# A change to a kernel

A Trainium2 kernel in raw Bass. Each change is traced through the code before it is run; then its result is given, and at the end why.

## The inputs

From the reference program:

~~~python
D_MODEL = 1024
BATCH = 1
SEQ = 1024
DEPTH = 1
DEC_BATCH = 8
DEC_SEQ = 16
PAST_LEN = 1024
CHUNK = 64
D_MIX = D_MODEL
D_ATTN = D_MIX // 2
D_POOL = D_MIX - D_ATTN
HEAD_DIM = 64
N_Q_HEADS = D_ATTN // HEAD_DIM
N_KV_HEADS = 2
Q_PER_KV = N_Q_HEADS // N_KV_HEADS
D_KV = N_KV_HEADS * HEAD_DIM
WINDOW = 128
WIN_CHUNKS = WINDOW // CHUNK
ROPE_THETA = 10000.0
POOL_WINDOWS = (2, 4, 8, 16)
N_POOL_GROUPS = len(POOL_WINDOWS)
POOL_GROUP = D_POOL // N_POOL_GROUPS
POOL_HIST = max(POOL_WINDOWS) - 1
D_IN = D_ATTN + 2 * D_KV + D_ATTN + D_POOL + D_POOL
LN_EPS = 1e-5
DN_ALPHA = (2 * DEPTH) ** 0.25
DN_BETA = (8 * DEPTH) ** -0.25
NEG_INF = -1e30
kernel_name = "hybrid_swa_sink_pool_streaming_step"
_drawn_inputs = setup_inputs
def setup_inputs(seed: int = 0) -> dict:
    key = jax.random.key(seed)
    ks = jax.random.split(key, 16)
    f32 = jnp.float32
    rows = min(WINDOW, PAST_LEN)
    nrm = lambda k, s, sc: jax.random.normal(k, s, f32) * sc
    w_in = nrm(ks[7], (DEPTH, D_MODEL, D_IN), D_MODEL ** -0.5)
    v0 = D_ATTN + D_KV
    w_in = w_in.at[:, :, v0:v0 + D_KV].multiply(DN_BETA)
    return {
        "x_prompt": nrm(ks[0], (BATCH, SEQ, D_MODEL), 1.0),
        "x_sample": nrm(ks[1], (DEC_BATCH, DEC_SEQ, D_MODEL), 1.0),
        "cache_k": nrm(ks[2], (DEPTH, DEC_BATCH, rows, N_KV_HEADS, HEAD_DIM), 1.0),
        "cache_v": nrm(ks[3], (DEPTH, DEC_BATCH, rows, N_KV_HEADS, HEAD_DIM), DN_BETA),
        "state_pool": nrm(ks[4], (DEPTH, DEC_BATCH, POOL_HIST, D_POOL), 1.0),
        "c_prompt": nrm(ks[5], (BATCH, D_MODEL), 1.0),
        "c_sample": nrm(ks[6], (DEC_BATCH, D_MODEL), 1.0),
        "w_ada": nrm(ks[8], (DEPTH, D_MODEL, 3 * D_MODEL), 0.5 * D_MODEL ** -0.5),
        "b_ada": nrm(ks[9], (DEPTH, 3 * D_MODEL), 0.02),
        "w_in": w_in,
        "attn_sinks": nrm(ks[10], (DEPTH, N_Q_HEADS), 0.5),
        "w_pool": nrm(ks[11], (DEPTH, N_POOL_GROUPS, POOL_GROUP, POOL_GROUP), POOL_GROUP ** -0.5),
        "pool_scale": 1.0 + nrm(ks[12], (DEPTH, D_POOL), 0.1),
        "w_out": nrm(ks[13], (DEPTH, D_MIX, D_MODEL), DN_BETA * D_MIX ** -0.5),
        "ln_g": 1.0 + nrm(ks[14], (DEPTH, D_MODEL), 0.05),
        "ln_b": nrm(ks[15], (DEPTH, D_MODEL), 0.02),
    }
def setup_inputs(seed=0):
    import zlib
    import numpy as np
    out = dict(_drawn_inputs(seed))
    spreads = {}
    factors = {'state_pool': 5.01, 'attn_sinks': 8.0, 'pool_scale': 8.0, 'ln_b': 2.869}
    for name, (base, spread) in spreads.items():
        noise = np.random.default_rng([zlib.crc32(name.encode()), seed]).standard_normal(out[name].shape)
        drawn = base * np.exp(spread * noise) if base else spread * noise
        out[name] = __import__('jax').numpy.asarray(drawn.astype(out[name].dtype))
    for name, factor in factors.items():
        out[name] = (out[name] * factor).astype(out[name].dtype)
    return out
~~~

## The kernel

This version passes the check below. Parts that the changes do not touch are left out, as marked.

~~~python
import concourse.bass as bass
from concourse import mybir
import numpy as np
F32 = mybir.dt.float32
F32R = mybir.dt.float32r
ALU = mybir.AluOpType
ACT = mybir.ActivationFunctionType
AX = mybir.AxisListType
P = 128
D = 1024
SEQ = 1024
NSEQ = 8
LS = 16
TOK = SEQ + NSEQ * LS
KT = D // P
TILES = TOK // P
NCH = 3
CW = TOK // NCH
PW2 = SEQ - 2 * CW
HD = 64
QB = 64
NQ = 16
WIN = 128
# ... lines 24 to 27 left out
EPS = 1e-5
SCALE = HD ** -0.5
# ... lines 30 to 36 stand in the diff
GROUPS = [3, 2, 1, 0]
U_BLK = [10 + 2 * GROUPS.index(g) for g in range(4)]
# ... lines 39 to 45 stand in the diff
        units += [("k", 0, c), ("v", 0, c)]
    units += [("ga", j, c) for j in range(4) for c in range(NCH)]
# ... lines 48 to 62 left out
UNITS = unit_list()
NU = len(UNITS)
BLOCK_OF = {"k": [K_BLK], "v": [V_BLK], "ga": GA_BLK, "q": Q_BLK, "u": U_BLK, "gp": GP_BLK}
def block_of(n):
    kind, j, _ = UNITS[n]
    return BLOCK_OF[kind][j] if kind in BLOCK_OF else None
LAST_UNIT = {block_of(n): n for n in range(NU) if block_of(n) is not None}
FIRST_UNIT = {block_of(n): n for n in reversed(range(NU)) if block_of(n) is not None}
LAST_PROJ = max(LAST_UNIT.values())
FREED_BY_ACT = ("v", "u", "r")
def freed_count(n):
    act = UNITS[n][0] in FREED_BY_ACT
    return act, sum((UNITS[m][0] in FREED_BY_ACT) == act for m in range(n + 1))
def count(kinds, n):
    return sum(UNITS[m][0] in kinds for m in range(n + 1))
def unit_index(kind, j, c):
    return UNITS.index((kind, j, c))
# ... lines 80 to 90 stand in the diff
    nk = min(i + 1, 3) * QB
    return min(nk, WIN), max(nk - WIN, 0)
# ... lines 93 to 95 left out
NEW = WIN - QB
OUTPUTS = [(t, 512 * half, 512) for t in range(TILES) for half in range(2)]
OUTPUTS[-1:] = [(TILES - 1, 512, 256), (TILES - 1, 768, 256)]
# ... lines 99 to 105 stand in the diff
                histT, ln_g, ln_b, ident_d, sel_d, ebc_d, brow_d, cos_d, sin_d,
                y_out, kT_out, vT_out, upT_out, usT_out, kcT_out, vc_out):
    top = [nc.sbuf_base + 31 & ~31]
    def place(name, shape, dt=F32, at=None):
        size = 4
        for s in shape[1:]:
            size *= s
        if at is None:
            at = top[0]
            top[0] = (at + size + 31) & ~31
        return nc.alloc_sbuf_tensor_at(name, shape, dt, offset=at)
    def region(size):
        at = top[0]
        top[0] = (at + size + 31) & ~31
        return at
    r_h = region(2 * KT * TOK * 4)
    h_hi = place("h_hi", [P, KT, TOK], F32R, at=r_h)
    h_lo = place("h_lo", [P, KT, TOK], F32R, at=r_h + KT * TOK * 4)
# ... lines 124 to 141 stand in the diff
    vT = place("vT", [P, TOK], at=r_p)
# ... lines 143 to 149 stand in the diff
    rt2 = place("rt2", [P, 2, CW], at=r_u + 2 * CW * 4)
    cosT = place("cosT", [P, TOK], at=r_u + 4 * CW * 4)
# ... lines 152 to 157 left out
    w_raw = place("w_raw", [P, RAW, KT, P])
# ... lines 159 to 168 left out
    w_hi = place("w_hi", [P, 2, KT, P], F32R, at=r_hl)
    w_lo = place("w_lo", [P, 2, KT, P], F32R, at=r_hl + 2 * KT * P * 4)
    m_hi = place("m_hi", [P, 2, KT, P], F32R, at=r_hl)
    m_lo = place("m_lo", [P, 2, KT, P], F32R, at=r_hl + 2 * KT * P * 4)
    part = place("part", [P, 2, 512])
# ... lines 174 to 176 left out
    ident = place("ident", [P, P])
# ... lines 178 to 181 left out
    cpad = place("cpad", [P, KT, 32])
    bT = place("bT", [P, 24])
    shT = place("shT", [P, KT, 9])
    s1T = place("s1T", [P, KT, 9])
# ... lines 186 to 195 left out
    rstd = place("rstd", [P, 2 * TILES])
    nmr = place("nmr", [P, 2 * TILES])
# ... lines 198 to 207 left out
    proj_ps = nc.alloc_psum_tensor("proj_ps", [P, 3, 512], F32)
    s_ps = nc.alloc_psum_tensor("s_ps", [P, 2, 512], F32)
    t_ps = nc.alloc_psum_tensor("t_ps", [P, 2, 512], F32)
    o_ps = nc.alloc_psum_tensor("o_ps", [P, 512], F32)
    sem = nc.alloc_semaphore
# ... lines 213 to 219 stand in the diff
    ld_hist = sem("ld_hist"); ld_ln = sem("ld_ln")
    ld_xf = [sem(f"ld_xf{i}") for i in range(2)]
    st_y = [sem(f"st_y{i}") for i in range(2)]
# ... lines 223 to 235 stand in the diff
        return slice(CW * c, CW * (c + 1))
# ... lines 237 to 243 stand in the diff
        def _(sp):
            sp.dma_start(cT[:], cT_d).then_inc(ld_c, 16)
# ... lines 246 to 265 stand in the diff
            def load_kv(p):
                pair = slice(2 * p, 2 * p + 2)
                sp.dma_start(Ks[:, p], kcT[pair].rearrange("s p t -> p s t")).then_inc(ld_kv[p], 16)
                sp.dma_start(Vs[:, p], vc[pair].rearrange("s p d -> p s d")).then_inc(ld_kv[p], 16)
# ... lines 270 to 278 left out
            def store_u(s):
                g = GROUPS[s]
# ... lines 281 to 318 stand in the diff
            load_w(6)
            load_w(7)
            load_w(8)
            sp.wait_ge(rope_done, NCH)
            sp.dma_start(kT_out, kT[:, SEQ - WIN:TOK]).then_inc(st_k, 16)
            sp.wait_ge(act_free, NCH)
            sp.dma_start(vT_out, vT[:, SEQ - WIN:TOK]).then_inc(st_v, 16)
# ... lines 326 to 352 left out
            sp.wait_ge(unit_done, LAST_PROJ + 1)
            sp.dma_start(lnG[:], ln_g.to_broadcast([P, D])).then_inc(ld_ln, 16)
# ... lines 355 to 361 stand in the diff
                sp.dma_start(xf[:, t % 2, :], x_all[t]).then_inc(ld_xf[t % 2], 16)
# ... lines 363 to 365 left out
            last = TILES - 1
# ... lines 367 to 377 left out
        def _(pe):
            def ada(a, slices=range(KT)):
                if a < 4:
                    w = wada[a]
                else:
                    w = wada_late
# ... lines 384 to 398 stand in the diff
                pe.wait_ge(ada_evac, a + 1)
                if a:
                    pe.wait_ge(mod_done, a)
# ... lines 402 to 428 stand in the diff
                    dd = sB if j % 2 == 0 else sA
                    mm = pe.matmul(bank[:, 0:CW], wp[:, j, :], dd[:, cols(c)], start=True, stop=True)
                elif kind == "r":
                    pe.wait_ge(ld_brow, 16)
                    mm = pe.matmul(bank[:], ebc[:, j, :], part[:, c, :], start=True, stop=True)
# ... lines 434 to 462 stand in the diff
                    if m < 4:
                        c = 4 * m + i
                        w = P if c < NQ - 1 else QB
                        mm = pe.transpose(t_ps[0:w, m % 2, P * i:P * (i + 1)], vT[:, QB * c:QB * c + w], ident[:])
                    else:
                        t0 = SEQ + LS * (4 * (m - 4) + i)
                        mm = pe.transpose(t_ps[0:NEW + LS, m % 2, P * i:P * (i + 1)], vT[:, t0 - NEW:t0 + LS], ident[:])
# ... lines 470 to 570 left out
            def output(ms, k):
                for m in ms:
# ... lines 573 to 576 left out
                    pe.matmul(o, m_hi[:, t % 2, k, :], wo_lo[:, k, w], start=False, stop=False)
# ... lines 578 to 612 stand in the diff
                for i in SLOTS.get(n, []):
                    slot(i)
            pe.wait_ge(mhi_done, 1)
            pe.wait_ge(mlo_v, 1)
            wait_bank(NU)
            wait_bank(NU + 1)
# ... lines 619 to 624 left out
            for m in range(2, len(OUTPUTS)):
# ... lines 626 to 631 left out
                else:
                    pe.wait_ge(g_done, m - 2)
# ... lines 634 to 637 left out
        @block.scalar
# ... lines 639 to 660 stand in the diff
                    act.wait_ge(unit_done, LAST_UNIT[b - 2] + 1)
                act.activation(w_hi[:, b % 2], w_raw[:, b % RAW], ACT.Copy).then_inc(whi_done, 1)
            def evac_unit(n):
                kind, j, c = UNITS[n]
# ... lines 665 to 719 left out
            def mixed_high(t):
                act.wait_ge(mix_done, 2 * t + 2 if t < TILES - 1 else NSTEP)
                act.wait_ge(dve_free, freed_count(unit_index("z", GROUPS[3], t // 3))[1])
                if t >= 2:
                    act.wait_ge(y_done, 2 * (t - 1))
                act.activation(m_hi[:, t % 2], mixed[:, :, P * t:P * (t + 1)], ACT.Copy).then_inc(mhi_done, 1)
# ... lines 726 to 761 stand in the diff
            after = {7: 4, 11: 5}
            for n in range(6, NU):
# ... lines 764 to 787 left out
        def _(dve):
            steps = [0]
            def link(ins):
                steps[0] += 1
                ins.then_inc(dve_step, 1)
                dve.wait_ge(dve_step, steps[0])
            def stats(t, src):
                b = t % 2
                dve.bn_stats(bnst[:, b, 0:6], src[:, 0:512])
                link(dve.bn_stats(bnst[:, b, 6:12], src[:, 512:1024]))
                mean_var(t)
            def mean_var(t, pieces=2):
                b = t % 2
                link(dve.bn_aggr(mv[:, b, :], bnst[:, b, 0:6 * pieces]))
# ... lines 802 to 850 stand in the diff
                if kind in ("v", "u", "r"):
                    return
                if kind in ("k", "q"):
# ... lines 854 to 870 left out
                    last = dve.tensor_tensor(qP[:, nq * c:nq * c + pw // QB, j, :], a, b, ALU.add)
                    if c == 2:
                        a, b = (x[:, r, pw:CW].rearrange("p (s t) -> p s t", t=LS) for x in (rt1, rt2))
                        last = dve.tensor_tensor(qS[:, :, j, :], a, b, ALU.add)
                    last.then_inc(rope_done, 1)
                elif kind in ("ga", "gp"):
# ... lines 877 to 884 stand in the diff
                    dve.wait_ge(unit_done, n + 1)
                    dve.wait_ge(dve_free, freed_count(unit_index("gp", j, c))[1])
                    dst = mixed[:, 4 + j, cols(c)]
                    dve.scalar_tensor_tensor(dst, src, psc2[:, j:j + 1], dst, ALU.mult, ALU.mult).then_inc(dve_free, 1)
# ... lines 889 to 964 left out
            dve.memset(mhalf[:], -0.5).then_inc(consts_v, 1)
            dve.wait_ge(thc_done, 1)
            dve.scalar_tensor_tensor(cpad[:, :, 0:9], thc[:], 1.0, cT[:], ALU.add, ALU.mult).then_inc(c_done, 1)
            for m in range(HIST):
                last = dve.memset(invc[:, m:m + 1], 1.0 / (m + 1))
            link(last)
# ... lines 971 to 1009 stand in the diff
                if n == 9:
# ... lines 1011 to 1014 left out
                kind, j, c = UNITS[n]
# ... lines 1016 to 1029 left out
            for m, (t, w0, n) in enumerate(OUTPUTS):
                row = 0 if t < TILES - 1 else 1
                w = slice(w0, w0 + n)
                r = yr[:, t % 2, w]
                dve.wait_ge(y_done, m + 1)
# ... lines 1035 to 1041 stand in the diff
                dve.wait_ge(g_done, m + 1)
                dve.wait_ge(ld_xf[t % 2], 16 * (t // 2 + 1))
                dve.scalar_tensor_tensor(r, xf[:, t % 2, w], ALPHA, r, ALU.mult, ALU.add).then_inc(r_done, 1)
                dve.wait_ge(r_done, m + 1)
                size = 512 if t < TILES - 1 else 256
                for c in range(w0 // size, (w0 + n) // size):
                    last = dve.bn_stats(bnst[:, (TILES + t) % 2, 6 * c:6 * c + 6], yr[:, t % 2, size * c:size * (c + 1)])
# ... lines 1049 to 1062 left out
        def _(pool):
            steps = [0]
            def link(ins):
                steps[0] += 1
                ins.then_inc(pool_step, 1)
                pool.wait_ge(pool_step, steps[0])
            def inv_std(t):
                pool.wait_ge(stats_done, t + 1)
                power = pool.tensor_tensor(rstd[:, t:t + 1], veps[:, t:t + 1], mhalf[:], ALU.pow)
                if t < TILES:
                    link(power)
                    power = pool.tensor_tensor(nmr[:, t:t + 1], nmu[:, t:t + 1], rstd[:, t:t + 1], ALU.mult)
                power.then_inc(rstd_done, 1)
# ... lines 1076 to 1086 stand in the diff
                    pool.wait_ge(rope_done, 15)
                    link(pool.memset(uext[:, 0:HIST], 0.0))
                pool.wait_ge(act_free, freed_count(unit_index("u", g, 1 + part))[1])
# ... lines 1090 to 1094 left out
                for m in range(g + 1):
# ... lines 1096 to 1098 left out
                    ins = pool.tensor_tensor(dst[:, a:b], src[:, a:b], src[:, a - lag:b - lag], ALU.add)
# ... lines 1100 to 1103 left out
                    ins.then_inc(sum_done, 1)
            pool.wait_ge(consts_v, 1)
# ... lines 1106 to 1122 stand in the diff
                w_low(b)
# ... lines 1124 to 1138 left out
def projection_columns():
    perm = head_dims()
    pair = [np.r_[HD * j:HD * (j + 1), HD * (4 + j):HD * (5 + j)] for j in range(4)]
    qpair = [np.r_[HD * j + perm, HD * (4 + j) + perm] for j in range(4)]
    k = 512 + np.r_[perm, HD + perm]
    v = 640 + np.arange(P)
# ... lines 1145 to 1150 stand in the diff
    inv = (10000.0 ** (-np.arange(half) / half)).astype(np.float32)
    ang = (inv[:, None] * pos[None, :]).astype(np.float64)
# ... lines 1153 to 1156 left out
    ident = np.eye(P, dtype=np.float32)
# ... lines 1158 to 1167 left out
def kernel(x_prompt, x_sample, cache_k, cache_v, state_pool, c_prompt, c_sample, w_ada, b_ada, w_in, attn_sinks, w_pool,
# ... lines 1169 to 1171 left out
    A = np.asarray
    cos, sin, ident, sel, ebc = tables()
# ... lines 1174 to 1178 left out
    pair = np.concatenate([np.r_[HD * j:HD * (j + 1), HD * (4 + j):HD * (5 + j)] for j in range(4)])
    arrays = {
# ... lines 1181 to 1187 stand in the diff
        "pscale_d": A(pool_scale)[0].reshape(4, P).T,
        "sinkp_d": np.repeat(sinks.reshape(4, 2).T, QB, axis=0),
        "sinks_d": np.tile(np.repeat(sinks.reshape(2, 4).T, LS, axis=0), (2, 1)),
# ... lines 1191 to 1221 left out
~~~

## The check

Each version is built for the chip and then run in the instruction-level simulator with its race detector on. The run must end, and the outputs must be finite and agree with the reference within bounds. A version can fail by a data race, a semaphore race, a deadlock, NaN or inf, wrong values, a read of memory that it has not written, or a refusal by the build. The simulator fills memory that was never written with NaN and refuses most reads of bytes that still belong to an earlier tile.

## Change 1, to the kernel above

~~~diff
--- before.py
+++ after.py
@@ -30,7 +30,6 @@
 UE = HIST + SEQ
 UW = UE + NSEQ * (HIST + LS)
 UB = (UW + 7) // 8 * 8
-ADA = [0, 2, 1, 3, 4, 5]
 K_BLK, V_BLK = 0, 1
 GA_BLK = [2, 3, 4, 5]
 Q_BLK = [6, 7, 8, 9]
@@ -39,7 +38,7 @@
 GP_BLK = [11 + 2 * GROUPS.index(g) for g in range(4)]
 NBLK = 18
 RAW = 4
-XS = 6
+HX = 5
 def unit_list():
     units = []
     for c in range(NCH):
@@ -80,11 +79,15 @@
 GATES = [n for n in range(NU) if UNITS[n][0] in ("ga", "gp")]
 PLACES = [n for n in range(28, LAST_PROJ) if block_of(n) is not None] + [NU - 1] + [NU + m for m in range(1, 2 * TILES)]
 SLOTS = {PLACES[4 * s // 3]: [s] for s in range(NSTEP + 2)}
-H_ORDER = [(c, g) for pair in ((0, 1), (2, 3)) for c in range(2) for g in pair] + [(2, g) for g in range(4)]
-POOL_LOW = [(0, 0), (0, 2), (1, 2), (2, 0), (2, 2)]
-EARLY = 3
-def low_count(c, g):
-    return sum((x in POOL_LOW) == ((c, g) in POOL_LOW) for x in H_ORDER[:H_ORDER.index((c, g)) + 1])
+T_ORDER = [("p", c, k) for c in range(2) for k in range(4)] + [("p", c, k) for a in (4, 6) for c in range(2) for k in (a, a + 1)]
+T_ORDER += [("s", 2, 0)] + [("p", 2, k) for k in range(4)] + [("s", 2, 1)] + [("p", 2, k) for k in range(4, KT)]
+HI_ORDER = T_ORDER[:16] + [T_ORDER[m] for m in (17, 16, 18, 19, 20, 22, 21, 23, 24, 25)]
+LOW_ORDER = [x for x in T_ORDER if x[0] == "p"]
+SPARE_UNIT = 2
+BANK_BEFORE = {5: 3, 6: 0}
+DVE_LOW = 3
+def hi_count(x):
+    return HI_ORDER.index(x) + 1
 def keys_of(i):
     if i >= NQ:
         return WIN, LS
@@ -99,7 +102,7 @@
 POOL_WO = (3, 4)
 def wo_low_count(k):
     same = sum((x in POOL_WO) == (k in POOL_WO) for x in range(k + 1))
-    return NBLK + same if k in POOL_WO else same
+    return NBLK - DVE_LOW + same if k in POOL_WO else same
 def seconds(i):
     return sum(keys_of(s)[1] > 0 for s in range(i + 1))
 def hybrid_step(nc, x_all, cT_d, bT_d, w_ada, w_in, w_out, w_pool, pscale_d, sinkp_d, sinks_d, kcT, vc, kc_tail, vc_tail,
@@ -124,18 +127,18 @@
     wo_hi = place("wo_hi", [P, KT, D], F32R, at=r_h)
     wo_lo = place("wo_lo", [P, KT, D], F32R, at=r_h + KT * TOK * 4)
     r_mx = region(KT * TOK * 4)
-    xnT = place("xnT", [P, KT, TOK], at=r_mx)
+    xs = place("xs", [P, TILES, D], at=r_mx)
     mixed = place("mixed", [P, KT, TOK], at=r_mx)
     r_q = region(4 * TOK * 4)
     qP = place("qP", [P, NQ, 4, QB], at=r_q)
     qS = place("qS", [P, NSEQ, 4, LS], at=r_q + NQ * 4 * QB * 4)
-    xs = place("xs", [P, XS, D], at=r_q)
     wada_late = place("wada_late", [P, KT, 512], at=r_q)
-    wada = [place(f"wada{i}", [P, KT, 512], at=r_h + o * TOK * 4) for i, o in enumerate((0, KT, KT // 2, KT + KT // 2))]
-    r_a = top[0]
+    wada = [place(f"wada{i}", [P, KT, 512], at=at) for i, at in enumerate((r_h, r_h + KT // 2 * TOK * 4, r_h + 3 * KT // 2 * TOK * 4, r_q))]
+    r_v = top[0]
     Vc = place("Vc", [P, NQ, P])
+    hx = place("hx", [P, HX, CW], at=r_v)
+    assert HX * CW <= (NQ - 1) * P
     r_p = top[0]
-    assert r_q + XS * D * 4 <= r_p
     Pb = place("Pb", [P, 2, 4, 192])
     PT1 = place("PT1", [P, 512])
     PT2 = place("PT2", [P, 512])
@@ -143,7 +146,9 @@
     r_k = top[0]
     kT = place("kT", [P, TOK])
     th = place("th", [P, 2, CW])
+    r_ks = top[0]
     Ks = place("Ks", [P, NSP, 2, WIN])
+    hs = place("hs", [P, 2, KT // 2, P], at=r_ks)
     Vs = place("Vs", [P, NSP, 2, P])
     r_u = region(3 * UB * 4)
     rt1 = place("rt1", [P, 2, CW], at=r_u)
@@ -213,7 +218,7 @@
     ld_c = sem("ld_c"); ld_id = sem("ld_id"); ld_small = sem("ld_small"); ld_cs = sem("ld_cs"); ld_brow = sem("ld_brow")
     ld_ada = [[sem(f"ld_ada{i}_{h}") for h in range(2)] for i in range(4)]
     ld_late = sem("ld_late")
-    ld_x = [sem(f"ld_x{i}") for i in range(XS)]
+    ld_x = [sem(f"ld_x{i}") for i in range(TILES)]
     ld_w = [sem(f"ld_w{i}") for i in range(RAW)]
     ld_wo = [sem(f"ld_wo{k}") for k in range(KT)]
     ld_kv = [sem(f"ld_kv{i}") for i in range(NSP)]
@@ -223,13 +228,13 @@
     st_u = sem("st_u"); st_misc = sem("st_misc"); st_k = sem("st_k"); st_v = sem("st_v")
     ada_done = sem("ada_done"); sel_done = sem("sel_done"); xt_done = sem("xt_done"); unit_done = sem("unit_done")
     vt_done = sem("vt_done"); s_done = sem("s_done"); t_done = sem("t_done"); pv_done = sem("pv_done"); y_done = sem("y_done")
-    thc_done = sem("thc_done"); xn_done = sem("xn_done"); ada_evac = sem("ada_evac"); xte_hi = sem("xte_hi")
+    thc_done = sem("thc_done"); xn_done = sem("xn_done"); ada_evac = sem("ada_evac"); hs_done = sem("hs_done")
     hhi_done = sem("hhi_done"); whi_done = sem("whi_done"); act_free = sem("act_free"); th_done = sem("th_done")
     exp_done = sem("exp_done"); es_done = sem("es_done"); pt1_done = sem("pt1_done"); mhi_done = sem("mhi_done")
-    dve_step = sem("dve_step"); c_done = sem("c_done"); stats_done = sem("stats_done"); xte_lo = sem("xte_lo"); mod_done = sem("mod_done")
+    dve_step = sem("dve_step"); c_done = sem("c_done"); stats_done = sem("stats_done"); mod_done = sem("mod_done")
     hx_done = sem("hx_done"); hlo_v = sem("hlo_v"); dve_free = sem("dve_free"); rope_done = sem("rope_done")
     d_done = sem("d_done"); max_done = sem("max_done"); p_done = sem("p_done"); pt2_done = sem("pt2_done"); mix_done = sem("mix_done")
-    vte_done = sem("vte_done"); mlo_v = sem("mlo_v"); mlo_p = sem("mlo_p"); r_done = sem("r_done"); g_done = sem("g_done"); wlo_v = sem("wlo_v"); consts_v = sem("consts_v")
+    vte_done = sem("vte_done"); mlo_v = sem("mlo_v"); mlo_p = sem("mlo_p"); r_done = sem("r_done"); g_done = sem("g_done"); wlo_v = sem("wlo_v"); wlo_e = sem("wlo_e"); consts_v = sem("consts_v")
     pool_step = sem("pool_step"); rstd_done = sem("rstd_done"); wlo_done = sem("wlo_done"); hlo_p = sem("hlo_p"); sum_done = sem("sum_done")
     yb_done = sem("yb_done")
     def cols(c):
@@ -237,7 +242,12 @@
     def w_out_raw(k):
         return wo_raw[:, (NBLK + k) % RAW, :] if k < RAW else wo_rest[:, k - RAW, :]
     def unit_bank(n):
-        return s_ps[:, 0, :] if n == EARLY else proj_ps[:, n % 3, :]
+        return s_ps[:, 0, :] if n == SPARE_UNIT else proj_ps[:, 2 if n == SPARE_UNIT + 1 else n % 3, :]
+    def w_low_done(eng, b):
+        if b < DVE_LOW:
+            eng.wait_ge(wlo_e, b + 1)
+        else:
+            eng.wait_ge(wlo_done, b - DVE_LOW + 1)
     block = nc.Block()
     with block as block:
         @block.sync
@@ -246,20 +256,18 @@
             def load_ada(a):
                 for h in range(2):
                     k = slice(KT // 2 * h, KT // 2 * (h + 1))
-                    sp.dma_start(wada[a][:, k, :], w_ada[ADA[a]][:, k, :]).then_inc(ld_ada[a][h], 16)
+                    sp.dma_start(wada[a][:, k, :], w_ada[a][:, k, :]).then_inc(ld_ada[a][h], 16)
             def load_x(t):
-                if t >= XS:
-                    sp.wait_ge(xt_done, 2 * (t - XS + 1))
-                sp.dma_start(xs[:, t % XS, :], x_all[t]).then_inc(ld_x[t % XS], 16)
+                sp.dma_start(xs[:, t, :], x_all[t]).then_inc(ld_x[t], 16)
             def load_w(b):
                 if b >= RAW:
                     sp.wait_ge(whi_done, b - RAW + 1)
-                    sp.wait_ge(wlo_done, b - RAW + 1)
+                    w_low_done(sp, b - RAW)
                 sp.dma_start(w_raw[:, b % RAW], w_in[b]).then_inc(ld_w[b % RAW], 16)
             def load_w_out(k):
                 if k < RAW:
                     sp.wait_ge(whi_done, NBLK + k - RAW + 1)
-                    sp.wait_ge(wlo_done, NBLK + k - RAW + 1)
+                    w_low_done(sp, NBLK + k - RAW)
                 elif k == RAW:
                     sp.wait_ge(s_done, NQ)
                 sp.dma_start(w_out_raw(k), w_out[k]).then_inc(ld_wo[k], 16)
@@ -281,38 +289,38 @@
                 sp.wait_ge(act_free, freed_count(unit_index("u", g, NCH - 1))[1])
                 sp.dma_start(upT_out[g], uext[:, UE - HIST:UE]).then_inc(st_u, 16)
                 sp.dma_start(usT_out[g], samples_u()[:, :, LS:HIST + LS]).then_inc(st_u, 16)
-            load_ada(0)
             load_x(0)
+            load_x(1)
+            load_x(2)
             sp.dma_start(ident[:], ident_d).then_inc(ld_id, 16)
             sp.dma_start(sel[:], sel_d).then_inc(ld_id, 16)
             sp.dma_start(bT[:], bT_d).then_inc(ld_id, 16)
-            load_x(1)
-            load_x(2)
-            load_ada(1)
+            load_ada(0)
             load_w(0)
             load_w(1)
+            load_ada(1)
             load_x(3)
             load_x(4)
             load_x(5)
+            load_ada(2)
+            load_ada(3)
             load_x(6)
             load_x(7)
             load_x(8)
-            load_ada(2)
-            load_ada(3)
+            load_w(2)
             sp.dma_start(cosT[:], cos_d).then_inc(ld_cs, 16)
             sp.dma_start(sinT[:], sin_d).then_inc(ld_cs, 16)
-            load_w(2)
+            load_w(3)
             sp.dma_start(ebc[:], ebc_d).then_inc(ld_small, 16)
             sp.dma_start(wp[:], w_pool).then_inc(ld_small, 16)
             sp.dma_start(psc[:], pscale_d).then_inc(ld_small, 16)
             sp.dma_start(skp[:], sinkp_d).then_inc(ld_small, 16)
             sp.dma_start(sks[:], sinks_d).then_inc(ld_small, 16)
-            load_w(3)
-            sp.wait_ge(xt_done, 2 * TILES)
-            sp.dma_start(wada_late[:], w_ada[ADA[4]]).then_inc(ld_late, 16)
+            sp.wait_ge(ada_done, 4)
+            sp.dma_start(wada_late[:], w_ada[4]).then_inc(ld_late, 16)
             load_w(4)
             sp.wait_ge(ada_done, 5)
-            sp.dma_start(wada_late[:], w_ada[ADA[5]]).then_inc(ld_late, 16)
+            sp.dma_start(wada_late[:], w_ada[5]).then_inc(ld_late, 16)
             load_w(5)
             sp.wait_ge(ada_evac, 6)
             sp.dma_start(part[9:10, :, :], brow_d).then_inc(ld_brow, 16)
@@ -355,7 +363,7 @@
             sp.dma_start(lnB[:], ln_b.to_broadcast([P, D])).then_inc(ld_ln, 16)
             sp.wait_ge(whi_done, NBLK + KT)
             sp.wait_ge(wlo_v, KT - len(POOL_WO))
-            sp.wait_ge(wlo_done, NBLK + len(POOL_WO))
+            w_low_done(sp, NBLK + len(POOL_WO) - 1)
             for t in range(TILES):
                 if t >= 2:
                     sp.wait_ge(r_done, 2 * (t - 1))
@@ -384,15 +392,18 @@
                     pe.wait_ge(ld_late, 16 * (a - 3))
                 if a == 0:
                     pe.wait_ge(c_done, 1)
-                if a >= 2:
-                    pe.wait_ge(ada_evac, a - 1)
-                if a == 4:
-                    pe.wait_ge(act_free, freed_count(EARLY)[1])
+                if 1 <= a < 4:
+                    pe.wait_ge(ada_evac, a)
+                elif a == 4:
+                    pe.wait_ge(dve_free, freed_count(SPARE_UNIT)[1])
+                elif a == 5:
+                    pe.wait_ge(ada_evac, 4)
+                b = a % 2 if a >= 4 else 1
                 for k in slices:
                     if a < 4 and k % (KT // 2) == 0:
                         pe.wait_ge(ld_ada[a][k // (KT // 2)], 16)
                     g = 32 * (k % 4)
-                    mm = pe.matmul(s_ps[g:g + 32, a % 2, :], cpad[:, k, :], w[:, k, :], start=(k < 4), stop=(k >= 4), tile_position=(0, g))
+                    mm = pe.matmul(s_ps[g:g + 32, b, :], cpad[:, k, :], w[:, k, :], start=(k < 4), stop=(k >= 4), tile_position=(0, g))
                 if slices[-1] == KT - 1:
                     mm.then_inc(ada_done, 1)
             def select(a):
@@ -402,27 +413,60 @@
                 for m in range(4):
                     mm = pe.matmul(o_ps[:, 9 * m:9 * m + 9], part[:, a % 2, P * m:P * (m + 1)], sel[:], start=True, stop=True)
                 mm.then_inc(sel_done, 1)
-            def x_transpose(t):
-                pe.wait_ge(xn_done, t + 1)
-                if t == 0:
-                    pe.wait_ge(ld_id, 48)
-                for h in range(2):
-                    if t:
-                        pe.wait_ge(xte_hi if h else xte_lo, t)
-                    for k in range(4):
-                        mm = pe.transpose(t_ps[:, h, P * k:P * (k + 1)], xs[:, t % XS, P * (4 * h + k):P * (4 * h + k + 1)], ident[:])
+            def x_transpose(*taus):
+                for tau in taus:
+                    kind, c, k = T_ORDER[tau]
+                    b = tau % 2
+                    if tau == 0:
+                        pe.wait_ge(ld_id, 48)
+                    if tau >= 2:
+                        pe.wait_ge(hx_done, tau - 1)
+                    if kind == "s":
+                        pe.wait_ge(xn_done, TILES)
+                        for i in range(4):
+                            m = 4 * k + i
+                            mm = pe.transpose(t_ps[:, b, P * i:P * (i + 1)], xs[:, TILES - 1, P * m:P * (m + 1)], ident[:])
+                    else:
+                        for t in range(3 * c, min(3 * c + 3, TILES - 1)):
+                            pe.wait_ge(xn_done, t + 1)
+                            i = t - 3 * c
+                            mm = pe.transpose(t_ps[:, b, P * i:P * (i + 1)], xs[:, t, P * k:P * (k + 1)], ident[:])
                     mm.then_inc(xt_done, 1)
             def wait_bank(n):
-                if n == EARLY:
-                    pe.wait_ge(ada_evac, 3)
-                elif n >= 3:
-                    act, v = freed_count(n - 3 if n != EARLY + 3 else 0)
+                if n >= 4:
+                    act, v = freed_count(BANK_BEFORE.get(n, n - 3))
                     pe.wait_ge(act_free if act else dve_free, v)
-            def unit(n, slices=range(KT)):
+            def weights_ready(b):
+                pe.wait_ge(whi_done, b + 1)
+                w_low_done(pe, b)
+            def first_unit(n, slices, taus=()):
                 kind, j, c = UNITS[n]
                 bank = unit_bank(n)
+                b = block_of(n)
+                w = b % 2
+                taus = list(taus)
                 if slices[0] == 0:
                     wait_bank(n)
+                    weights_ready(b)
+                for k in slices:
+                    if c == 2 and k % 4 == 0:
+                        pe.wait_ge(hhi_done, hi_count(("s", 2, k // 4)))
+                    pe.wait_ge(hhi_done, hi_count(("p", c, k)))
+                    pe.matmul(bank[:, 0:CW], w_hi[:, w, k, :], h_hi[:, k, cols(c)], start=(k == 0), stop=False)
+                    pe.matmul(bank[:, 0:CW], w_lo[:, w, k, :], h_hi[:, k, cols(c)], start=False, stop=False)
+                    if taus:
+                        x_transpose(taus.pop(0))
+                for k in slices:
+                    pe.wait_ge(hlo_p, LOW_ORDER.index(("p", c, k)) + 1)
+                    if c == 2:
+                        pe.wait_ge(hlo_v, k // 4 + 1)
+                    mm = pe.matmul(bank[:, 0:CW], w_hi[:, w, k, :], h_lo[:, k, cols(c)], start=False, stop=(k == KT - 1))
+                if slices[-1] == KT - 1:
+                    mm.then_inc(unit_done, 1)
+            def unit(n):
+                kind, j, c = UNITS[n]
+                bank = unit_bank(n)
+                wait_bank(n)
                 if kind == "z":
                     pe.wait_ge(d_done, GROUPS.index(j) + 1)
                     pe.wait_ge(ld_small, 80)
@@ -434,29 +478,20 @@
                 else:
                     b = block_of(n)
                     w = b % 2
-                    if n == FIRST_UNIT[b] and slices[0] == 0:
-                        pe.wait_ge(whi_done, b + 1)
-                        pe.wait_ge(wlo_done, b + 1)
-                    if kind == "k":
-                        for k in slices:
-                            if k % 2 == 0:
-                                pe.wait_ge(hhi_done, H_ORDER.index((c, k // 2)) + 1)
-                            pe.matmul(bank[:, 0:CW], w_hi[:, w, k, :], h_hi[:, k, cols(c)], start=(k == 0), stop=False)
-                            pe.matmul(bank[:, 0:CW], w_lo[:, w, k, :], h_hi[:, k, cols(c)], start=False, stop=False)
-                        for k in slices:
-                            if k % 2 == 0:
-                                pe.wait_ge(hlo_p if (c, k // 2) in POOL_LOW else hlo_v, low_count(c, k // 2))
-                            mm = pe.matmul(bank[:, 0:CW], w_hi[:, w, k, :], h_lo[:, k, cols(c)], start=False, stop=(k == KT - 1))
-                    else:
-                        for k in slices:
-                            hi, lo = h_hi[:, k, cols(c)], h_lo[:, k, cols(c)]
-                            pe.matmul(bank[:, 0:CW], w_hi[:, w, k, :], hi, start=(k == 0), stop=False)
-                            pe.matmul(bank[:, 0:CW], w_hi[:, w, k, :], lo, start=False, stop=False)
-                            mm = pe.matmul(bank[:, 0:CW], w_lo[:, w, k, :], hi, start=False, stop=(k == KT - 1))
-                if slices[-1] == KT - 1:
-                    mm.then_inc(unit_done, 1)
+                    if n == FIRST_UNIT[b]:
+                        weights_ready(b)
+                    for k in range(KT):
+                        hi, lo = h_hi[:, k, cols(c)], h_lo[:, k, cols(c)]
+                        pe.matmul(bank[:, 0:CW], w_hi[:, w, k, :], hi, start=(k == 0), stop=False)
+                        pe.matmul(bank[:, 0:CW], w_hi[:, w, k, :], lo, start=False, stop=False)
+                        mm = pe.matmul(bank[:, 0:CW], w_lo[:, w, k, :], hi, start=False, stop=(k == KT - 1))
+                mm.then_inc(unit_done, 1)
             def v_transposes(m):
-                pe.wait_ge(vte_done, m - 1) if m >= 2 else pe.wait_ge(xte_hi if m else xte_lo, TILES)
+                if m >= 2:
+                    pe.wait_ge(vte_done, m - 1)
+                else:
+                    pe.wait_ge(hx_done, len(T_ORDER))
+                    pe.wait_ge(hhi_done, len(HI_ORDER))
                 if m == 0:
                     pe.wait_ge(act_free, NCH)
                 for i in range(4):
@@ -578,35 +613,37 @@
                     mm = pe.matmul(o, m_lo[:, t % 2, k, :], wo_hi[:, k, w], start=False, stop=(k == KT - 1))
                     if k == KT - 1:
                         mm.then_inc(y_done, 1)
-            low, high = range(KT // 2), range(KT // 2, KT)
+            x_transpose(0, 1)
             ada(0)
-            x_transpose(0)
-            x_transpose(1)
-            ada(1, low)
-            x_transpose(2)
-            ada(1, high)
             select(0)
+            first_unit(0, (0, 1), (2, 3))
+            first_unit(1, (0, 1))
+            ada(1)
             select(1)
-            unit(0, low)
-            x_transpose(3)
-            unit(1, low)
-            x_transpose(4)
-            x_transpose(5)
+            first_unit(0, (2, 3))
+            first_unit(1, (2, 3))
             ada(2)
-            x_transpose(6)
+            x_transpose(4, 5)
             select(2)
-            ada(3, low)
-            unit(2, low)
-            ada(3, high)
-            x_transpose(7)
+            first_unit(2, (0, 1, 2, 3), (6, 7))
+            ada(3)
+            first_unit(3, (0, 1), (8, 9))
             select(3)
-            x_transpose(8)
-            unit(3, low)
-            for n in range(4):
-                unit(n, high)
+            first_unit(3, (2, 3))
+            first_unit(0, (4, 5), (10,))
+            first_unit(1, (4, 5), (11,))
+            first_unit(2, (4, 5), (12,))
+            first_unit(3, (4, 5), (13,))
+            first_unit(0, (6, 7), (14,))
+            first_unit(1, (6, 7), (15,))
+            first_unit(2, (6, 7), (16,))
+            first_unit(3, (6, 7), (17,))
+            x_transpose(18)
+            first_unit(4, range(KT), range(19, len(T_ORDER)))
+            first_unit(5, range(KT))
             after = {6: [(v_transposes, 0), (v_transposes, 1)], 7: [(ada, 4), (v_transposes, 2), (v_transposes, 3)],
                      8: [(v_transposes, 4), (v_transposes, 5)], 11: [(ada, 5)]}
-            for n in range(4, NU):
+            for n in range(6, NU):
                 unit(n)
                 for f, a in after.get(n, []):
                     f(a)
@@ -639,22 +676,25 @@
         def _(act):
             def normalise(t):
                 act.wait_ge(rstd_done, t + 1)
-                act.activation(xs[:, t % XS, :], xs[:, t % XS, :], ACT.Identity, bias=nmr[:, t:t + 1], scale=rstd[:, t:t + 1]).then_inc(xn_done, 1)
+                act.activation(xs[:, t, :], xs[:, t, :], ACT.Identity, bias=nmr[:, t:t + 1], scale=rstd[:, t:t + 1]).then_inc(xn_done, 1)
             def evac_ada(a):
                 act.wait_ge(ada_done, a + 1)
                 if a >= 2:
                     act.wait_ge(sel_done, min(a - 1, 4))
-                act.activation(part[:, a % 2, :], s_ps[:, a % 2, :], ACT.Identity, scale=0.5).then_inc(ada_evac, 1)
-            def evac_xt(t):
-                if 3 <= t < 6:
-                    act.wait_ge(xt_done, 2 * t + 1)
-                    act.activation(xnT[:, 0:4, P * t:P * (t + 1)], t_ps[:, 0, :].rearrange("p (k t) -> p k t", t=P), ACT.Copy).then_inc(xte_lo, 1)
-                act.wait_ge(xt_done, 2 * t + 2)
-                act.activation(xnT[:, 4:8, P * t:P * (t + 1)], t_ps[:, 1, :].rearrange("p (k t) -> p k t", t=P), ACT.Copy).then_inc(xte_hi, 1)
-            def h_high(c, groups=range(4)):
-                for g in groups:
-                    act.wait_ge(hx_done, H_ORDER.index((c, g)) + 1)
-                    act.activation(h_hi[:, 2 * g:2 * g + 2, cols(c)], xnT[:, 2 * g:2 * g + 2, cols(c)], ACT.Copy).then_inc(hhi_done, 1)
+                b = a % 2 if a >= 4 else 1
+                act.activation(part[:, a % 2, :], s_ps[:, b, :], ACT.Identity, scale=0.5).then_inc(ada_evac, 1)
+            def h_high(*which):
+                for m in which:
+                    kind, c, k = HI_ORDER[m]
+                    tau = T_ORDER.index(HI_ORDER[m])
+                    if kind == "s":
+                        act.wait_ge(hs_done, k + 1)
+                        act.activation(h_hi[:, 4 * k:4 * k + 4, SEQ:TOK], hs[:, k], ACT.Copy).then_inc(hhi_done, 1)
+                    else:
+                        pw = CW if c < 2 else PW2
+                        act.wait_ge(hx_done, tau + 1)
+                        i = LOW_ORDER.index(HI_ORDER[m])
+                        act.activation(h_hi[:, k, CW * c:CW * c + pw], hx[:, i % HX, 0:pw], ACT.Copy).then_inc(hhi_done, 1)
             def w_high(b):
                 act.wait_ge(ld_w[b % RAW], 16 * (b // RAW + 1))
                 if b >= 2:
@@ -726,36 +766,30 @@
             act.wait_ge(ld_c, 16)
             act.activation(thc[:], cT[:], ACT.Tanh, scale=0.5).then_inc(thc_done, 1)
             normalise(0)
+            normalise(1)
+            normalise(2)
             evac_ada(0)
-            normalise(1)
-            evac_xt(0)
-            normalise(2)
-            evac_xt(1)
-            evac_xt(2)
             w_high(0)
+            h_high(0, 1)
             w_high(1)
             evac_ada(1)
-            h_high(0, (0, 1))
+            h_high(2, 3)
             normalise(3)
             normalise(4)
-            evac_xt(3)
             normalise(5)
-            evac_xt(4)
+            evac_ada(2)
+            h_high(4, 5, 6, 7)
+            evac_ada(3)
             normalise(6)
-            evac_xt(5)
-            evac_ada(2)
+            h_high(8, 9)
             normalise(7)
-            h_high(1, (0, 1))
-            evac_xt(6)
+            h_high(10)
             normalise(8)
-            evac_ada(3)
-            evac_xt(7)
-            evac_xt(8)
-            h_high(0, (2, 3))
-            h_high(1, (2, 3))
+            h_high(11, 12, 13, 14, 15)
             evac_unit(1)
-            h_high(2)
+            h_high(*range(16, 21))
             evac_unit(3)
+            h_high(*range(21, len(HI_ORDER)))
             w_high(2)
             evac_unit(5)
             w_high(3)
@@ -802,49 +836,46 @@
                 dve.tensor_scalar(nmu[:, t:t + 1], mv[:, b, 0:1], -1.0, None, ALU.mult)
                 dve.tensor_scalar(veps[:, t:t + 1], mv[:, b, 1:2], EPS, None, ALU.add).then_inc(stats_done, 1)
             def x_stats(t):
-                dve.wait_ge(ld_x[t % XS], 16 * (t // XS + 1))
-                stats(t, xs[:, t % XS, :])
+                dve.wait_ge(ld_x[t], 16)
+                stats(t, xs[:, t, :])
             def w_low(b):
                 dve.wait_ge(whi_done, b + 1)
-                dve.tensor_tensor(w_lo[:, b % 2], w_raw[:, b % RAW], w_hi[:, b % 2].bitcast(F32), ALU.subtract).then_inc(wlo_done, 1)
-            def evac_xt(t):
-                dve.wait_ge(xt_done, 2 * t + 1)
-                dve.tensor_copy(xnT[:, 0:4, P * t:P * (t + 1)], t_ps[:, 0, :].rearrange("p (k t) -> p k t", t=P)).then_inc(xte_lo, 1)
+                dve.tensor_tensor(w_lo[:, b % 2], w_raw[:, b % RAW], w_hi[:, b % 2].bitcast(F32), ALU.subtract).then_inc(wlo_e, 1)
             def modulation(a):
                 dve.wait_ge(sel_done, a + 1)
                 if a == 0:
                     dve.wait_ge(ld_id, 48)
-                ci = ADA[a]
-                dst = shT if ci < 2 else s1T
-                k0 = 4 * (ci % 2)
-                dve.scalar_tensor_tensor(dst[:, k0:k0 + 4, :], o_ps[:, 0:36].rearrange("p (k s) -> p k s", s=9), 0.0 if ci < 2 else 1.0,
-                                         bT[:, 4 * ci:4 * ci + 4].unsqueeze(2).to_broadcast([P, 4, 9]), ALU.add, ALU.add).then_inc(mod_done, 1)
-            def h_ops(c, groups=range(4)):
-                dve.wait_ge(mod_done, groups[-1] + 1)
-                tiles = 3 * c + 3 if c < 2 else TILES - 1
-                dve.wait_ge(xte_hi, tiles)
-                dve.wait_ge(xte_lo, tiles)
-                pw = CW if c < 2 else PW2
-                for g in groups:
-                    for k in (2 * g, 2 * g + 1):
-                        x = xnT[:, k, CW * c:CW * c + pw]
-                        last = dve.tensor_scalar(x, x, s1T[:, k, 0:1], shT[:, k, 0:1], ALU.mult, ALU.add)
-                    if c < 2:
-                        last.then_inc(hx_done, 1)
-                if c == 2:
-                    link(last)
-            def h_samples(half):
-                dve.wait_ge(xte_hi, TILES)
-                dve.wait_ge(xte_lo, TILES)
-                ks = slice(KT // 2 * half, KT // 2 * (half + 1))
-                v = xnT[:, ks, SEQ:TOK].rearrange("p k (s t) -> p k s t", t=LS)
-                link(dve.tensor_tensor(v, v, s1T[:, ks, 1:9].unsqueeze(3).to_broadcast([P, KT // 2, NSEQ, LS]), ALU.mult))
-                dve.tensor_tensor(v, v, shT[:, ks, 1:9].unsqueeze(3).to_broadcast([P, KT // 2, NSEQ, LS]), ALU.add).then_inc(hx_done, 2)
-            def h_low(c, groups):
-                for g in groups:
-                    dve.wait_ge(hhi_done, H_ORDER.index((c, g)) + 1)
-                    w = slice(2 * g, 2 * g + 2)
-                    dve.tensor_tensor(h_lo[:, w, cols(c)], xnT[:, w, cols(c)], h_hi[:, w, cols(c)].bitcast(F32), ALU.subtract).then_inc(hlo_v, 1)
+                ks = slice(2 * a, 2 * a + 2)
+                sums = o_ps[:, 0:36].rearrange("p (k s) -> p k s", s=9)
+                for m, (dst, one) in enumerate(((shT, 0.0), (s1T, 1.0))):
+                    bias = bT[:, KT * m + 2 * a:KT * m + 2 * a + 2].unsqueeze(2).to_broadcast([P, 2, 9])
+                    last = dve.scalar_tensor_tensor(dst[:, ks, :], sums[:, 2 * m:2 * m + 2, :], one, bias, ALU.add, ALU.add)
+                last.then_inc(mod_done, 1)
+            def h_full(*taus):
+                for tau in taus:
+                    kind, c, k = T_ORDER[tau]
+                    b = tau % 2
+                    if kind == "s":
+                        ks = slice(4 * k, 4 * k + 4)
+                        dve.wait_ge(mod_done, 2 * k + 2)
+                        dve.wait_ge(xt_done, tau + 1)
+                        v = hs[:, k].rearrange("p k (s t) -> p k s t", t=LS)
+                        x = t_ps[:, b, :].rearrange("p (k s t) -> p k s t", k=4, t=LS)
+                        dve.tensor_tensor(v, x, s1T[:, ks, 1:9].unsqueeze(3).to_broadcast([P, 4, NSEQ, LS]), ALU.mult).then_inc(hx_done, 1)
+                        dve.wait_ge(hx_done, tau + 1)
+                        dve.tensor_tensor(v, v, shT[:, ks, 1:9].unsqueeze(3).to_broadcast([P, 4, NSEQ, LS]), ALU.add).then_inc(hs_done, 1)
+                        continue
+                    i = LOW_ORDER.index(T_ORDER[tau])
+                    pw = CW if c < 2 else PW2
+                    if i >= HX:
+                        dve.wait_ge(hlo_p, i - HX + 1)
+                    dve.wait_ge(mod_done, k // 2 + 1)
+                    dve.wait_ge(xt_done, tau + 1)
+                    dve.tensor_scalar(hx[:, i % HX, 0:pw], t_ps[:, b, 0:pw], s1T[:, k, 0:1], shT[:, k, 0:1], ALU.mult, ALU.add).then_inc(hx_done, 1)
+            def samples_low(half):
+                dve.wait_ge(hhi_done, hi_count(("s", 2, half)))
+                ks = slice(4 * half, 4 * half + 4)
+                dve.tensor_tensor(h_lo[:, ks, SEQ:TOK], hs[:, half], h_hi[:, ks, SEQ:TOK].bitcast(F32), ALU.subtract).then_inc(hlo_v, 1)
             def evac_unit(n):
                 kind, j, c = UNITS[n]
                 src = unit_bank(n)[:, 0:CW]
@@ -877,8 +908,7 @@
                     i = count(("ga", "gp"), n) - 1
                     dve.wait_ge(th_done, i + 1)
                     if n == FIRST_UNIT[GA_BLK[0]]:
-                        dve.wait_ge(hlo_p, len(POOL_LOW))
-                        dve.wait_ge(hhi_done, 12)
+                        dve.wait_ge(xt_done, len(T_ORDER))
                     dst = mixed[:, j if kind == "ga" else 4 + j, cols(c)]
                     dve.scalar_tensor_tensor(dst, th[:, i % 2, :], 1.0, src, ALU.add, ALU.mult).then_inc(dve_free, 1)
                 else:
@@ -971,39 +1001,32 @@
             x_stats(0)
             x_stats(1)
             x_stats(2)
-            evac_xt(0)
-            evac_xt(1)
-            evac_xt(2)
+            modulation(0)
             w_low(0)
-            modulation(0)
+            h_full(0, 1)
             w_low(1)
+            x_stats(3)
             modulation(1)
-            h_ops(0, (0, 1))
-            x_stats(3)
-            h_low(0, (1,))
+            h_full(2, 3)
             x_stats(4)
             x_stats(5)
+            h_full(4)
+            modulation(2)
+            h_full(5, 6, 7)
             x_stats(6)
+            h_full(8)
             x_stats(7)
+            h_full(9)
+            modulation(3)
             x_stats(8)
-            h_ops(1, (0, 1))
-            modulation(2)
-            h_low(1, (0, 1))
-            evac_xt(6)
-            evac_xt(7)
-            modulation(3)
-            h_ops(0, (2, 3))
-            evac_xt(8)
-            h_ops(1, (2, 3))
-            h_low(0, (3,))
-            h_ops(2, (0, 1))
-            h_low(1, (3,))
-            h_samples(0)
-            h_ops(2, (2, 3))
-            h_samples(1)
+            h_full(*range(10, 19))
+            samples_low(0)
+            h_full(19, 20, 21, 22, 23)
+            samples_low(1)
+            h_full(24, 25)
             evac_unit(0)
-            h_low(2, (1, 3))
             evac_unit(2)
+            w_low(2)
             evac_unit(4)
             after = {6: [0, 1], 7: [2, 3], 8: [4, 5]}
             for n in range(6, NU):
@@ -1035,7 +1058,7 @@
                 if m == 0:
                     dve.wait_ge(act_free, freed_count(unit_index("r", 1, 1))[1])
                     dve.wait_ge(whi_done, NBLK + KT)
-                    dve.wait_ge(wlo_done, NBLK + len(POOL_WO))
+                    w_low_done(dve, NBLK + len(POOL_WO) - 1)
                 if t >= 2 and w0 == 0:
                     dve.wait_ge(st_y[t % 2], 16 * (t // 2))
                 dve.tensor_tensor(r, proj_ps[:, (NU + m) % 3, 0:n], gateB[:, row, w], ALU.mult).then_inc(g_done, 1)
@@ -1076,11 +1099,15 @@
             def w_low(b):
                 pool.wait_ge(whi_done, b + 1)
                 pool.tensor_tensor(w_lo[:, b % 2], w_raw[:, b % RAW], w_hi[:, b % 2].bitcast(F32), ALU.subtract).then_inc(wlo_done, 1)
-            def h_low(c, groups):
-                for g in groups:
-                    pool.wait_ge(hhi_done, H_ORDER.index((c, g)) + 1)
-                    w = slice(2 * g, 2 * g + 2)
-                    pool.tensor_tensor(h_lo[:, w, cols(c)], xnT[:, w, cols(c)], h_hi[:, w, cols(c)].bitcast(F32), ALU.subtract).then_inc(hlo_p, 1)
+            def h_low(*which):
+                for i in which:
+                    x = LOW_ORDER[i]
+                    _, c, k = x
+                    pw = CW if c < 2 else PW2
+                    w = slice(CW * c, CW * c + pw)
+                    pool.wait_ge(hx_done, T_ORDER.index(x) + 1)
+                    pool.wait_ge(hhi_done, hi_count(x))
+                    pool.tensor_tensor(h_lo[:, k, w], hx[:, i % HX, 0:pw], h_hi[:, k, w].bitcast(F32), ALU.subtract).then_inc(hlo_p, 1)
             def window_sums(s, part):
                 g = GROUPS[s]
                 if s == 0 and part == 0:
@@ -1106,17 +1133,19 @@
             inv_std(0)
             inv_std(1)
             inv_std(2)
-            h_low(0, (0,))
+            h_low(0, 1)
             inv_std(3)
+            h_low(2, 3)
             inv_std(4)
             inv_std(5)
+            h_low(4, 5, 6, 7)
             inv_std(6)
+            h_low(8)
             inv_std(7)
+            h_low(9)
             inv_std(8)
-            h_low(0, (2,))
-            h_low(1, (2,))
-            h_low(2, (0, 2))
-            for b in range(2, NBLK):
+            h_low(*range(10, len(LOW_ORDER)))
+            for b in range(DVE_LOW, NBLK):
                 s = (b - 12) // 2 if b < NBLK - 1 else 3
                 if b >= 12 and (b % 2 == 0):
                     window_sums(s, 0)
@@ -1145,6 +1174,8 @@
     ga = [768 + p for p in pair]
     pooled = [a for g in GROUPS for a in (1280 + P * g + np.arange(P), 1792 + P * g + np.arange(P))]
     return np.concatenate([k, v, *ga, *qpair, *pooled])
+def modulation_columns():
+    return np.concatenate([np.r_[256 * a:256 * (a + 1), D + 256 * a:D + 256 * (a + 1)] for a in range(4)] + [np.arange(2 * D, 3 * D)])
 def tables():
     pos = np.concatenate([np.arange(SEQ), np.tile(1024 + np.arange(LS), NSEQ)]).astype(np.float32)
     half = HD // 2
@@ -1181,7 +1212,7 @@
         "x_all": np.concatenate([A(x_prompt)[0], A(x_sample).reshape(-1, D)], 0).reshape(TILES, P, D),
         "cT_d": c_all.T.reshape(KT, P, 9).transpose(1, 0, 2),
         "bT_d": A(b_ada)[0].reshape(24, P).T,
-        "w_ada": A(w_ada)[0].reshape(KT, P, 6, 512).transpose(2, 1, 0, 3),
+        "w_ada": A(w_ada)[0][:, modulation_columns()].reshape(KT, P, 6, 512).transpose(2, 1, 0, 3),
         "w_in": A(w_in)[0][:, projection_columns()].reshape(KT, P, NBLK, P).transpose(2, 1, 0, 3),
         "w_out": A(w_out)[0][np.r_[pair, 512:1024]].reshape(KT, P, D),
         "w_pool": A(w_pool)[0].transpose(1, 0, 2),
~~~

### Trace

1. Hunk list.
- `ADA`, `XS`, `H_ORDER`, `POOL_LOW`, `EARLY` and `low_count` go. `HX`, `T_ORDER`, `HI_ORDER`, `LOW_ORDER`, `SPARE_UNIT`, `BANK_BEFORE`, `DVE_LOW` and `hi_count` come. `wo_low_count` is rebased.
- Placement: `xs` moves to `r_mx` with all 9 tiles, `wada` moves, `hx` overlays `Vc`, `hs` overlays `Ks`, `xnT` goes.
- Semaphores: `ld_x` becomes 9, `hs_done` and `wlo_e` are new, `xte_hi` and `xte_lo` go. `unit_bank` and `w_low_done` change.
- SP: load order and waits. PE: `ada` bank 1 for a<4, `x_transpose` per (c,k), `first_unit`, `v_transposes` waits, new schedule.
- ACT: `normalise`, `evac_ada`, `h_high`, schedule. DVE: `modulation`, `h_full`, `samples_low`, `mixed` guard, schedule. Pool: per-k `h_low`, `w_low` from 3. Host: `modulation_columns`.

2. Orders by hand. `T_ORDER`: 0-3 are (c0,k0-3), 4-7 (c1,k0-3), 8,9 (c0,k4,5), 10,11 (c1,k4,5), 12,13 (c0,k6,7), 14,15 (c1,k6,7), 16 is s0, 17-20 (c2,k0-3), 21 is s1, 22-25 (c2,k4-7). `HI_ORDER` is 0-15, 17, 16, 18, 19, 20, 22, 21, 23, 24, 25, which is 26 entries with none missing. `LOW_ORDER` has 24.

3. Bytes. `xs` is 9*1024*4 = 36864, and `r_mx` is 8*1152*4 = 36864, an exact fit. Each `wada` is 16384 B. wada0 covers `h_hi` k0-3 (0..16384), wada1 `h_hi` k4-7 (18432..34816), wada2 `h_lo` k4-7 (55296..71680), and wada3 fits in `r_q` (18432). `hx` is 5*384 = 1920 words per partition, and the assert bound is 15*128 = 1920. `hs` is 2*4*128 words; with NSP at 4 for 8 sequences in pairs, `Ks` holds 4096 B, as does `hs`. No new region is reserved.

4. Can h overwrite `wada` before its matmuls end? `h_hi` k0 is written after `hx_done` 1, behind `mod_done` 1, `sel_done` 1 and `ada_evac` 1, so ada 0 is over. For k>=4 `dve.wait_ge(mod_done, k // 2 + 1)` gives at least 3, so ada 1 and 2 are over. `wada_late` replaces wada3 behind `sp.wait_ge(ada_done, 4)`. The sample writes of k0-3 need mod 2, those of k4-7 need mod 4. No overlap in time.

5. Modulation values. Block a holds shift columns 256a.. and scale columns 1024+256a.. . m=0 takes sums 0:2 with bias `bT[:, 2a:2a+2]` and 0.0 into `shT`; m=1 takes sums 2:4 with `bT[:, 8+2a..]` and 1.0 into `s1T`. Rows k=2a,2a+1 match. Blocks 4 and 5 are the gate columns as before. Only the second op signals. The Trainium skill's TensorE and PSUM pages call the VectorE queue strict FIFO, and the readers wait for the later instruction.

6. PSUM banks. Units 0,1,2,3,4,5,6 use proj 0, proj 1, s 0, proj 2, proj 1, proj 2, proj 0. Unit 4 waits on unit 1, unit 5 on `BANK_BEFORE` 3, unit 6 on 0, unit 7 on 4, unit 8 on 5. ada 0-3 use s bank 1, each waiting for `ada_evac` a. ada 4 takes bank 0 after `freed_count(2)` = 2 on `dve_free`, and ada 5 bank 1 after `ada_evac` 4. Unit 2 stays open in s bank 0 while ada 3 runs in bank 1. The skill's PSUM page limits a start flag's clearing to its own bank and quadrants, so the open partial sums survive.

7. `t_ps`: transpose tau waits `hx_done` tau-1, so tau-2 has been read from that bank. Does a sample step keep one increment? The multiply reads `t_ps` and increments `hx_done`; the add leaves `t_ps` alone and increments `hs_done`. `dve.wait_ge(hx_done, tau + 1)` orders the add. `v_transposes` 0 and 1 wait for 26.

8. `hx` ring: write i>=5 waits `hlo_p` i-4, so Pool's read of i-5 is done. Pool itself waited for `hhi_done` of that item, so ACT's read is done too. First trip i=5: value 1; middle i=16 (tau 17): 12; last i=23: 19. Widths are 384 or 256 on both sides. `Vc` is written from `v_transposes` results; these follow unit 5, which waited `hlo_p` 24. The overlay is closed.

9. `hs` against `Ks`: `samples_low` waits `hhi_done` for its sample entry (18, then 23), and that follows `hs_done`. The calls of `load_kv` are left out, but no printed SP line before `sp.wait_ge(act_free, NCH)` calls it, and that wait follows unit 5, which needed `hlo_v` 2. The printed text shows no early load.

10. Deadlock, start. DVE stats 0-2, Pool inv_std, ACT normalise 0-2, then PE transposes 0,1 and ada 0. ACT evac 0, PE select 0, DVE modulation 0. ACT w_high 0, DVE w_low 0, h_full 0,1. ACT h_high 0,1, w_high 1; DVE w_low 1; Pool h_low 0,1. PE unit 0 k0,1 issues transposes 2,3 with `hx_done` 1,2 met. ada 1 follows evac 0 and select 1 follows evac 1, then modulation 1 permits h_full 2,3.

11. Middle. Transposes 4,5 need `xn_done` 6: stats 4,5 precede h_full(4), and Pool's inv_std 4,5 follow h_low(3), both reachable. Unit 2 k0 needs hhi 5, transpose 6 needs hx 5, transpose 7 needs hx 6, k3 needs hhi 8. Unit 3 issues 8 (hx 7) and 9 (hx 8). select 3 needs evac 3, which follows h_high 4-7. normalise 7 follows h_high 8,9; Pool reaches inv_std 7 after h_low 8, which needs only hhi 9. inv_std 8 follows h_low 9 (hhi 10). ACT's h_high(10) needs transpose 10, issued after unit 0 k4 on hhi 9. No cycle.

12. End of the front part. Transpose 16 needs `xn_done` 9; ACT does normalise 8 before h_high 11. Unit 4 k0 needs hhi 18 (tau 17, then s0), both fed by h_full up to 18. Transposes 19-22 follow k0-k3. k4 needs hhi 23: tau 22 is transposed after k3, s1 is tau 21, and evac_unit(3) before them on ACT needs only unit 3. Transpose 25 follows k6, and k7 needs hx 26. DVE samples_low(1) sits after tau 23, transposed after k4. The queue drains.

13. Weights. `w_low_done` uses `wlo_e` for 0-2 and `wlo_done` b-2 above. Pool makes 15 + 2 = 17; the final wait is 19-3+1 = 17, and `wo_low_count(3)` is 16. DVE w_low(2) waits whi 3; ACT's w_high(2) needs unit 4 done, which needs nothing later on DVE. `w_lo[0]` was last read by unit 4. Unit 5 needs act_free 2, already given.

14. `mixed` over `xs`: the first ga evacuation waits `xt_done` 26, and every transpose has read `xs` by then. Later ga and q units read h without waits, but PE has passed hhi 26, hlo_p 24 and hlo_v 2.

15. Operands: Pool touches only SBUF, VectorE takes one PSUM input at most, and shapes [P,4,8,16] agree. Evacuation bodies and some SP lines are left out; nothing printed contradicts them.

16. Weighing: no fault was found. The riskiest new access is DVE's write of `hx` over slots that ACT and Pool read; it is closed by `dve.wait_ge(hlo_p, i - HX + 1)` together with Pool's `hhi_done` wait. The remaining doubt lies in left-out lines that touch `Ks`, `Vc` or removed names. The forecast is a pass.

Verdict before the run: it passes the check (chance of passing: 88 in 100).

### Result

The version passed the check. It also gave the right result on a Trainium2 chip.

## Why change 1 passed

A near version read memory that it had not written, or went out of bounds:

~~~text
RuntimeError: Attempt to read data for sbuf tensor wada1_59 (id: 16) accessed memory that's potentially conflicting with
  - h_lo_50 (line 119, 
~~~

From that version to this one:

~~~diff
--- before.py
+++ after.py
@@ -134,5 +134,5 @@
     qS = place("qS", [P, NSEQ, 4, LS], at=r_q + NQ * 4 * QB * 4)
     wada_late = place("wada_late", [P, KT, 512], at=r_q)
-    wada = [place(f"wada{i}", [P, KT, 512], at=r_h + o * TOK * 4) for i, o in enumerate((0, KT, KT // 2, KT + KT // 2))]
+    wada = [place(f"wada{i}", [P, KT, 512], at=at) for i, at in enumerate((r_h, r_h + KT // 2 * TOK * 4, r_h + 3 * KT // 2 * TOK * 4, r_q))]
     r_v = top[0]
     Vc = place("Vc", [P, NQ, P])
@@ -317,4 +317,5 @@
             sp.dma_start(skp[:], sinkp_d).then_inc(ld_small, 16)
             sp.dma_start(sks[:], sinks_d).then_inc(ld_small, 16)
+            sp.wait_ge(ada_done, 4)
             sp.dma_start(wada_late[:], w_ada[4]).then_inc(ld_late, 16)
             load_w(4)
~~~

The change runs unit 0 on k 0 and 1 before `ada(1)`, so h is written while later w_ada blocks wait in the h buffers. The rule is the code's own overlay: a block may lie only under slices written after its matmuls end.

The near version put `wada1` at offset `KT`, the start of `h_lo`. Pool's first `h_low` writes `h_lo` k 0 once `hx_done` and `hhi_done` reach 1. That follows `mod_done` 1, hence only `ada(0)`. PE issues `ada(1)` after the low matmuls of units 0 and 1, so it would read overwritten bytes. The message names that pair: a read of `wada1_59` against `h_lo_50`. Which write met it is likely Pool's for k 0 or 1.

Here `wada1` covers bytes 18432 to 34816 of `h_hi` (k 4 to 7) and `wada2` bytes 55296 to 71680 (`h_lo` k 4 to 7). Writes there come after `dve.wait_ge(mod_done, k // 2 + 1)`, which is 3 for k 4, and `mod_done` 3 implies that `ada(1)` and `ada(2)` have ended. `wada3` moves to `r_q`, which `wada_late` also uses; `sp.wait_ge(ada_done, 4)` holds that load back. The version without this wait under the new placement was not run.

The trace in hindsight. The forecast was right. Step 4 decided it: it tied each `wada` placement to `mod_done` and to `ada_done` 4. Step 3's byte ranges recount correctly.

Step 11 is false in "which needs only hhi 9": `h_low` 8 also waits for `hx_done` 9. `hhi_done` 9 implies it, so no cycle appears.

Steps 9, 12 and 15 rested partly on left-out lines: the `load_kv` calls, the body of `evac_unit(3)`, and evacuation bodies. Step 5 inferred from a strict FIFO queue and the readers' wait for the later instruction that the unsignalled `shT` write has landed; queue order alone would not give that. The wait gives it: the readers in `h_full` wait for `mod_done`, which the `s1T` op issued after the `shT` write increments. The pass settles the doubts about left-out lines for the simulated run, and the chip gave the right result.

To carry over. When a reordering interleaves first uses of a buffer with loads still parked in it, check for each parked block that the earliest write to the exact slices it covers waits for that block's last matmul, and that where a buffer is moved onto another's region, the later user's first write is held behind the earlier one's last use, by a wait of its own or by one that already implies it.
